# A change to a kernel

A Trainium2 kernel in raw Bass. Each change is traced through the code before it is run; then its result is given, and at the end why.

## The inputs

From the reference program:

~~~python
D_MODEL = 1024
BATCH = 1
SEQ = 1024
DEPTH = 1
ATTN_HEADS = 4
ATTN_QK_DIM = 64
ATTN_V_DIM = 2 * ATTN_QK_DIM
ATTN_WIDTH = ATTN_HEADS * ATTN_V_DIM
QK_COLS = ATTN_HEADS * ATTN_QK_DIM
Q_BLOCK = 128
CONV_WIDTH = D_MODEL // 4
CONV_KERNEL = 31
SSM_WIDTH = D_MODEL // 4
SSM_GROUP = 16
SSM_GROUPS = SSM_WIDTH // SSM_GROUP
SSM_STATE = 64
MIX_WIDTH = ATTN_WIDTH + CONV_WIDTH + SSM_WIDTH
IN_COLS = 4 * QK_COLS + ATTN_WIDTH + 2 * CONV_WIDTH + SSM_WIDTH
REL_BUCKETS = 32
REL_MAX_EXACT = REL_BUCKETS // 2
REL_MAX_DIST = 128
N_EXPERT_GROUPS = 4
EXPERTS_PER_GROUP = 8
N_EXPERTS = N_EXPERT_GROUPS * EXPERTS_PER_GROUP
TOP_K_IN_GROUP = 2
EXPERT_FF = D_MODEL // 2
MOE_BLOCK = 256
RMS_EPS = 1e-6
LN_EPS = 1e-5
kernel_name = "hymba_diffattn_conformer_s5_hmoe"
~~~

The reference program's inputs, by name, type and shape:

~~~text
x: float32 [1, 1024, 1024]
rel_bias: float32 [32, 4]
ln1_g: float32 [1, 1024]
w_in: float32 [1, 1024, 2304]
lam_q1: float32 [1, 64]
lam_k1: float32 [1, 64]
lam_q2: float32 [1, 64]
lam_k2: float32 [1, 64]
subln_g: float32 [1, 128]
conv_w: float32 [1, 31, 256]
conv_b: float32 [1, 256]
conv_ln_g: float32 [1, 256]
conv_ln_b: float32 [1, 256]
ssm_lam_re: float32 [1, 16, 64]
ssm_lam_im: float32 [1, 16, 64]
ssm_log_dt: float32 [1, 16]
ssm_b_re: float32 [1, 16, 64, 16]
ssm_b_im: float32 [1, 16, 64, 16]
ssm_c_re: float32 [1, 16, 16, 64]
ssm_c_im: float32 [1, 16, 16, 64]
ssm_d: float32 [1, 256]
ssm_glu_w: float32 [1, 256, 256]
ssm_glu_b: float32 [1, 256]
w_out: float32 [1, 1024, 1024]
ln2_g: float32 [1, 1024]
group_router_w: float32 [1, 1024, 4]
group_router_b: float32 [1, 4]
expert_router_w: float32 [1, 1024, 32]
expert_router_b: float32 [1, 32]
w_gate: float32 [1, 32, 1024, 512]
w_up: float32 [1, 32, 1024, 512]
w_down: float32 [1, 32, 512, 1024]
final_g: float32 [1024]
~~~

## The kernel

This version passes the check below. Parts that the changes do not touch are left out, as marked.

~~~python
import math
from contextlib import ExitStack
import numpy as np
import concourse.bass as bass
import concourse.mybir as mybir
from concourse.mybir import ActivationFunctionType as ACT
from concourse.mybir import AluOpType as ALU
from concourse.mybir import AxisListType as AX
F32 = mybir.dt.float32
BF16 = mybir.dt.bfloat16
I32 = mybir.dt.int32
U32 = mybir.dt.uint32
P = 128
D = 1024
L = 1024
KD = D // P
NT = L // P
PROWS = 25 + 62
HEADS, DK, DV = 4, 64, 128
CH = 256
# ... lines 21 to 24 left out
NC = L // CHUNK
# ... lines 26 to 28 left out
EXPERTS, EGROUPS, EPG, FF = 32, 4, 8, 512
FK = FF // P
HALF = P // 2
MAXBLK = EXPERTS + 2 * L // HALF
EXTRA = MAXBLK - EXPERTS
AHEAD = 4
NBLK = MAXBLK + AHEAD
SLOTS = 3
SLOT = 3 * KD * FF
# ... lines 38 to 42 left out
ROUND = 12582912.0
PI = 3.1415925
CHUNKS = [(1024, "v"), (2048, "ssm"), (1280, "v"), (1792, "gate"), (1536, "a"),
# ... lines 46 to 53 left out
    return out
UNITS = units()
LAST_UNIT = {c: max(n for n, u in enumerate(UNITS) if u[0] == c) for c in range(len(CHUNKS))}
EARLY_UNITS = len(UNITS) - 2
MISC = ([("conv_to_tok", i) for i in range(4)] + [("ssm_to_ch", i) for i in range(4)]
# ... lines 59 to 65 stand in the diff
    return sum(parts(j) for j in range(k))
def tile_at(k, off):
    t, r = divmod(k - off, HEADS)
    return t if r == 0 and 0 <= t < NT else None
def unit_bank(u):
# ... lines 71 to 73 left out
def build(nc, t):
    with ExitStack() as ctx:
        def sb(name, shape, dt=F32):
            return ctx.enter_context(nc.sbuf_tensor(name, shape, dt))
        def sem(name):
            return ctx.enter_context(nc.semaphore(name))
        x2_dram = nc.dram_tensor("x2_rows", [L, D], F32, kind="Internal").ap()
        band_rows = nc.dram_tensor("band_rows", [HEADS, P, 384], F32, kind="Internal").ap()
        toep_rows = nc.dram_tensor("toep_rows", [GROUPS, GCH, 2 * P], F32, kind="Internal").ap()
        h2_dram = nc.dram_tensor("h2_rows", [L, D], F32, kind="Internal").ap()
        h2_half = h2_dram.rearrange("n (h d) -> (n h) d", h=2)
        x2_half = x2_dram.rearrange("n (h d) -> (n h) d", h=2)
        RD = sb("RD", [P, 8192])
# ... lines 87 to 94 left out
        RG = W[:, 32768:40960]
# ... lines 96 to 99 left out
        mixT = RD[:, :].rearrange("p (k n) -> p k n", k=KD)
# ... lines 101 to 103 left out
        x2 = RG[:, 2048:5120].rearrange("p (t n) -> p t n", t=3)
# ... lines 105 to 108 left out
        convo = RD[:, 4096:6144].rearrange("p (c n) -> p c n", c=2)
# ... lines 110 to 116 left out
        st = [RG[:, 6144:7168], RG[:, 7168:8192], RD[:, 6144:7168], RD[:, 7168:8192]]
# ... lines 118 to 121 left out
        CAR = RD[:, 0:1152].rearrange("p (a t h) -> p a t h", a=PAIRS, t=9)
        CAI = RD[:, 1152:2304].rearrange("p (a t h) -> p a t h", a=PAIRS, t=9)
        VBR = RD[:, 6144:7168].rearrange("p (a i h) -> p a i h", a=PAIRS, i=CHUNK)
        VBI = RD[:, 7168:8192].rearrange("p (a i h) -> p a i h", a=PAIRS, i=CHUNK)
        s0 = 2304
        def scratch(n):
# ... lines 128 to 130 left out
            return RD[:, s0 - n:s0]
# ... lines 132 to 152 left out
        xg = [RD[:, 512 * q:512 * q + 512] for q in range(AHEAD)]
        xgT = RD[:, 2048:2560]
        actT = RD[:, 2560:2816]
        actb = RD[:, 2816:3072]
        yb = [RD[:, 3072:3584], RD[:, 3584:4096]]
        ylast = RD[:, 4096:4608]
        ends = RD[:, 5376:5376 + EXPERTS].bitcast(I32)
        counts_i = RD[:, 5664:5671].bitcast(I32)
        cur = RD[:, 5680:5681].bitcast(U32)
        pdump = RD[:, 5690:5690 + 3 + AHEAD]
        stab = RD[:, 5408:5408 + (1 + SLOTS) * MAXBLK].bitcast(I32).rearrange("p (n b) -> p n b", n=1 + SLOTS)
        down1 = RD[:, 6144:8192].rearrange("p (k n) -> p k n", k=FK)
        upgate1 = W[:, 3 * SLOT:3 * SLOT + KD * FF].rearrange("p (k g n) -> p k g n", k=KD, g=2)
        x3 = W[:, 2 * SLOT:2 * SLOT + NT * D].rearrange("p (t n) -> p t n", t=NT)
        def slot_up(s):
            return W[:, s * SLOT:s * SLOT + KD * FF].rearrange("p (h k n) -> p h k n", h=2, k=KD // 2)
        def slot_gate(s):
            return W[:, s * SLOT + KD * FF:s * SLOT + 2 * KD * FF].rearrange("p (h k n) -> p h k n", h=2, k=KD // 2)
        def slot_down(s):
            return W[:, s * SLOT + 2 * KD * FF:(s + 1) * SLOT].rearrange("p (h k n) -> p h k n", h=2, k=FK // 2)
        r0 = 0
        def route(n):
# ... lines 175 to 177 left out
            return RD[:, r0 - n:r0]
        slot1h = route(2048).rearrange("p (r n) -> p r n", r=16)
        blk1h = route(16 * NBLK).rearrange("p (r n) -> p r n", r=16)
        bval = route(32 * NBLK).rearrange("p (r n v) -> p r n v", r=16, v=2)
        before0 = r0
# ... lines 183 to 190 left out
                          ("gate", 16), ("idx", 16), ("row", 16), ("stp", 16), ("slot", 16), ("tokv", 16)):
            RR[_name] = rr[:, _o:_o + _n]
            _o += _n
        assert _o <= 704
        def rrv(name, n=None):
# ... lines 196 to 201 stand in the diff
        pv = sb("pv", [P, PROWS])
        g1, g2k = pv[:, 0:8], pv[:, 8:16]
        g2e = sb("g2e", [P, KD])
        rw = sb("rw", [P, KD, 36])
        rbias = sb("rbias", [P, 36])
# ... lines 207 to 223 left out
        rstd2 = sb("rstd2", [P, NT])
# ... lines 225 to 235 left out
        logit = gluw[:, :, :].rearrange("p k n -> p (k n)")[:, 0:NT * 36].rearrange("p (t n) -> p t n", t=NT)
        iotai = RG[:, 0:128].bitcast(I32)
        iotaf = sb("iotaf", [P, P])
        padrow = sb("padrow", [P, 1])
        toki = RG[:, 128:136].bitcast(I32)
        tokf = sb("tokf", [P, NT])
        tabi = sb("tabi", [P, NBLK], U32)
        tabg = xr[:, 0:NBLK]
        psum = ctx.enter_context(nc.psum_tensor("psum", [P, 8, 512], F32))
        def bank(i):
            return psum[:, i, :]
# ... lines 247 to 317 left out
        misc_ev = sem("misc_ev")
# ... lines 319 to 326 left out
        x2_ok = sem("x2_ok")
# ... lines 328 to 330 left out
        h2_ok = sem("h2_ok")
        h2_out = sem("h2_out")
        h2T_ps = sem("h2T_ps")
        h2T_half = sem("h2T_half")
        h2T_ok = sem("h2T_ok")
        lg_ps = sem("lg_ps")
        lg_ok = sem("lg_ok")
        gd_ok = sem("gd_ok")
        ge_ok = sem("ge_ok")
        mm_ok = sem("mm_ok")
        rank_ps = sem("rank_ps")
# ... lines 342 to 347 stand in the diff
        cur_c = sem("cur_c")
        ex_cu = sem("ex_cu")
        ex_cd = sem("ex_cd")
        ex_xT = sem("ex_xT")
# ... lines 352 to 371 left out
        g2x = g2e[:, :].rearrange("p (h c) -> p c h", h=2).unsqueeze(3)
        fgb = band[:, :, :].rearrange("p h n -> p (h n)")
        def bc(ap, shape):
            return ap.to_broadcast(shape)
# ... lines 376 to 399 left out
        set_loads = [
# ... lines 401 to 403 left out
            (rbias[:, 0:4], t["group_router_b"].to_broadcast([P, EGROUPS])),
            (rbias[:, 4:36], t["expert_router_b"].to_broadcast([P, EXPERTS])),
# ... lines 406 to 410 left out
        def _(sp):
            def load_chunk(c):
# ... lines 413 to 419 left out
                for q in range(4):
                    col = base + CH * (q % 2) + DK * (q // 2)
                    sp.dma_start(win[:, c % 3, :, DK * q:DK * q + DK], rows[:, :, col:col + DK]).then_inc(win_in[c % 3], 16)
# ... lines 423 to 429 left out
            sp.dma_start(band_rows, bc(brow[:, :].unsqueeze(1), [HEADS, P, 384])).then_inc(band_dram, 16)
# ... lines 431 to 450 left out
            def load_up(p):
                sp.dma_start(slot_up(p % SLOTS), t["w_up"][0, expert(p)].rearrange("(h p k) n -> p h k n", h=2, p=P)).then_inc(wug_in[p % SLOTS], 16)
            def load_gate(p):
                sp.dma_start(slot_gate(p % SLOTS), t["w_gate"][0, expert(p)].rearrange("(h p k) n -> p h k n", h=2, p=P)).then_inc(wug_in[p % SLOTS], 16)
            def load_down(p):
                sp.dma_start(slot_down(p % SLOTS), t["w_down"][0, expert(p)].rearrange("(h p k) n -> p h k n", h=2, p=P)).then_inc(wd_in[p % SLOTS], 16)
# ... lines 457 to 468 left out
            for i in range(NT):
                sp.wait_ge(x2_ok, 2 * i + 2)
                sp.dma_start(x2_dram[i * P:(i + 1) * P, :], x2[:, i % 3, :]).then_inc(x2_out[i % 3], 16)
                if i + 2 < NT:
                    load_x(i + 2)
                sp.wait_ge(h2_ok, i + 1)
                sp.dma_start(h2_dram[i * P:(i + 1) * P, :].rearrange("p (k n) -> p k n", k=KD),
                             mixT[:, :, i * P:(i + 1) * P]).then_inc(h2_out, 16)
# ... lines 477 to 480 left out
                    load_gate(1)
                    load_down(1)
                    sp.dma_start(fgb, t["final_g"].rearrange("(o d) -> o d", o=1).to_broadcast([P, D])).then_inc(fg_in, 16)
            load_up(2)
# ... lines 485 to 490 stand in the diff
                return sp.value_load(ends[0:1, p:p + 1], min_val=1, max_val=MAXBLK)
            gone = {}
            for p in range(SLOTS, EXPERTS + 1):
                if p < EXPERTS:
                    gone[p] = last_of(p - SLOTS)
# ... lines 496 to 498 left out
                if p > SLOTS:
# ... lines 500 to 509 left out
        def _(pool):
            n = [0]
            def link(ins):
                n[0] += 1
                ins.then_inc(pool_c, 1)
                pool.wait_ge(pool_c, n[0])
            link(pool.memset(ident[:, :], 0.0))
            pool.affine_select(out=ident[:, :], in_=ident[:, :], compare_op=ALU.not_equal, fill=1.0, base=0,
# ... lines 518 to 532 left out
            link(pool.tensor_copy(iotaf[:, :], iotai[:, :]))
            link(pool.tensor_copy(tokf[:, :], toki[:, :]))
            link(pool.tensor_scalar(padrow[:, :], tokf[:, 0:1], float(HALF), None, ALU.is_ge))
            pool.tensor_scalar(padrow[:, :], padrow[:, :], 4.0 * L, None, ALU.add).then_inc(const_ok, 1)
            pool.wait_ge(band_in, 16)
            for h in range(HEADS):
                pool.affine_select(out=band[:, h, :], in_=band[:, h, :], compare_op=ALU.is_ge, fill=NEG / SCALE,
# ... lines 540 to 542 left out
            pool.tensor_tensor(uc, uc, bc(dbc.rearrange("p (g h) -> p g h", h=GCH).unsqueeze(2), [P, GROUPS, CHUNK, GCH]), ALU.mult).then_inc(ud_ok, 1)
# ... lines 544 to 546 left out
            for k in range(SCAN_STEPS):
                d = 1 << k
                w = [P, PAIRS, NC - d]
                pr = bc(PDR[:, k, :].unsqueeze(2), w)
                pi = bc(PDI[:, k, :].unsqueeze(2), w)
# ... lines 552 to 557 left out
                pool.tensor_tensor(a[0], a[0], a[1], ALU.subtract)
# ... lines 559 to 567 left out
            def head_scale(i):
# ... lines 569 to 571 left out
                o = mixT[:, 0:HEADS, i * P:(i + 1) * P]
                pool.tensor_tensor(o, o, bc(hrstd[:, :, i].unsqueeze(2), [P, HEADS, DV]), ALU.mult).then_inc(head_o, 1)
            for k in range(ITERS):
                i = tile_at(k, 7)
                if i is not None:
                    head_scale(i)
                i = tile_at(k, 13)
                if i is not None:
                    pool.wait_ge(ms2v_ok, i + 1)
                    pool.tensor_tensor(rstd2[:, i:i + 1], ms2v[:, i:i + 1], mhalf[:, 0:1], ALU.pow).then_inc(rstd2_ok, 1)
            pool.wait_ge(tab_ps, 1)
            pool.wait_ge(h2_out, 16 * NT)
            def gather(b):
                pool.indirect_dma_start(xg[b % AHEAD], None, h2_half,
                                        bass.IndirectOffsetOnAxis(ap=tabi[:, b:b + 1], axis=0),
                                        bounds_check=2 * L - 1, oob_is_err=False).then_inc(gather_in[b % AHEAD], 16)
            def add_rows(rows, y, done):
                pool.indirect_dma_start(x2_half, bass.IndirectOffsetOnAxis(ap=rows, axis=0), y, None,
                                        bounds_check=2 * L - 1, oob_is_err=False, compute_op=ALU.add).then_inc(done, 16)
            def block_io(b):
                pool.wait_ge(ex_xT, b + 1)
                gather(b + AHEAD)
                if b:
                    pool.wait_ge(ex_ye, b)
# ... lines 596 to 604 stand in the diff
                block_io(b)
            more = pool.value_load(counts_i[0:1, 0:1], min_val=0, max_val=EXTRA)
            def extra(k):
                if k < EXTRA:
                    with pool.If(more > k):
                        block_io(EXPERTS + k)
# ... lines 611 to 613 left out
            pool.tensor_copy(cur[:, 0:1], tabi[:, bass.ds(more + (EXPERTS - 1), 1)]).then_inc(cur_c, 1)
            got = [pool.value_load(counts_i[0:1, 1 + n:2 + n], min_val=16, max_val=16 * MAXBLK) for n in range(AHEAD + 2)]
# ... lines 616 to 629 left out
        def _(act):
            n = [0]
            def link(ins):
                n[0] += 1
                ins.then_inc(act_c, 1)
                act.wait_ge(act_c, n[0])
# ... lines 636 to 647 left out
            def evac(u):
                _, kind, i = UNITS[u]
                src = bank(unit_bank(u))
# ... lines 651 to 683 left out
            for i in range(4):
                act.wait_ge(uT_ps, i + 1)
                act.activation(UT[:, 4 * i:4 * i + 4, :].rearrange("p g c -> p (g c)"), bank(i), ACT.Copy).then_inc(uT_ev, 1)
            for i in range(4):
                act.wait_ge(wi_ps, i + 1)
                dst = (WinR, WinI)[i // 2]
                act.activation(dst[:, 4 * (i % 2):4 * (i % 2) + 4, :].rearrange("p a s -> p (a s)"), bank(i), ACT.Copy).then_inc(wi_ev, 1)
# ... lines 691 to 700 left out
            for i in range(4):
                act.wait_ge(vin_ps, i + 1)
                dst = (XR, XI)[i // 2]
                act.activation(dst[:, 4 * (i % 2):4 * (i % 2) + 4, 1:NC],
                               bank(i % 2).rearrange("p (a c) -> p a c", a=4)[:, :, 0:NC - 1], ACT.Copy).then_inc(vin_ev, 1)
# ... lines 706 to 712 left out
            def misc(n):
                kind, i = MISC[n]
                act.wait_ge(misc_ps, n + 1)
                src = bank(misc_bank(n))
                if kind == "conv_to_tok":
                    act.activation(convt[:, 2 * i:2 * i + 2, :].rearrange("p t n -> p (t n)"), src, ACT.Copy).then_inc(misc_ev, 1)
                elif kind == "ssm_to_ch":
                    c, jh = i // 2, i % 2
                    to = gT[:, c, :].rearrange("p (n j) -> p j n", j=CHUNK)[:, 4 * jh:4 * jh + 4, :]
                    act.activation(to, src.rearrange("p (j n) -> p j n", j=4), ACT.Copy).then_inc(misc_ev, 1)
                elif kind == "conv_to_ch":
                    c, half = i // 2, i % 2
                    z = convo[:, c, 512 * half:512 * half + 512]
                    act.activation(z, src, ACT.Identity, bias=lnb[:, c:c + 1], scale=lng[:, c:c + 1]).then_inc(misc_ev, 1)
                    act.wait_ge(misc_ev, n + 1)
                    act.activation(silu[:, i, :], z, ACT.Tanh, scale=0.5).then_inc(silu_t, 1)
                elif kind == "glu":
                    c, half = i // 2, i % 2
                    act.activation(glut[:, c, 512 * half:512 * half + 512], src, ACT.Tanh,
                                   bias=glub[:, c:c + 1], scale=0.5).then_inc(misc_ev, 1)
                else:
                    act.activation(mixT[:, 0:HEADS, i * P:(i + 1) * P], src.rearrange("p (h n) -> p h n", h=HEADS),
                                   ACT.Copy, scale=sg[:, 0:1]).then_inc(misc_ev, 1)
            for n_ in range(4):
                misc(n_)
# ... lines 738 to 742 left out
            for n_ in range(4, 12):
                misc(n_)
# ... lines 745 to 756 left out
            def p_evac(k, part):
# ... lines 758 to 761 left out
                act.activation(pT[k % 2][:, 4 * part:4 * part + n, :].rearrange("p k n -> p (k n)"),
                               bank(4)[:, 0:n * P], ACT.Copy).then_inc(pT_ev, 1)
            def o_evac(k):
                i, h = k // HEADS, k % HEADS
                src = bank(6)[:, 0:P]
# ... lines 767 to 770 left out
                act.activation(mixT[:, h, i * P:(i + 1) * P], src, ACT.Copy, scale=scale)
                act.activation(bank(6)[:, P:2 * P], src, ACT.Square, scale=scale, accum_out=hss[:, h, i:i + 1]).then_inc(head_ss, 1)
            act.wait_ge(conv_ok, 4)
            for k in range(ITERS):
# ... lines 775 to 789 left out
                i = tile_at(k, 8)
                if i is not None:
                    misc(FIRST_HEAD + i)
                i = tile_at(k, 12)
                if i is not None:
                    act.wait_ge(x2_ok, 2 * i + 2)
                    act.activation(mixT[:, :, i * P:(i + 1) * P], x2[:, i % 3, :].rearrange("p (c n) -> p c n", c=KD),
# ... lines 797 to 800 left out
            def tables(b):
                at = slice(b, b + 1) if isinstance(b, int) else bass.ds(b, 1)
                base = act.value_load(stab[0:1, 0, at], min_val=0, max_val=(SLOTS - 1) * SLOT)
                loads = [act.value_load(stab[0:1, 1 + n, at], min_val=1, max_val=EXPERTS) for n in range(SLOTS)]
                return base, [act.snap(v * 16) for v in loads]
            def down_copy(base, loads, used):
                for n in range(SLOTS):
# ... lines 808 to 812 left out
            def silu_gate(b):
                act.wait_ge(ex_u, b)
                act.activation(actb, bank(2)[:, 256:512], ACT.Silu).then_inc(ex_s, 1)
            def actT_evac(done):
                act.wait_ge(ex_aT, done)
                act.activation(actT, bank(1)[:, 0:256], ACT.Copy).then_inc(ex_aTe, 1)
            def y_evac(y, src, b, down, s, scat, done):
                gate = tabg[:, b:b + 1] if isinstance(b, int) else tabg[:, bass.ds(b, 1)]
# ... lines 821 to 824 left out
            def step(j, s):
# ... lines 826 to 831 left out
                if not (isinstance(b, int) and b == 0):
                    y_evac(yb[1 - s], bank(4 + (1 - s)), prev, b, 1 - s,
# ... lines 834 to 836 left out
            act.wait_ge(idx_ok, 1)
            for b in range(4):
                step(b // 2, b % 2)
            with act.Fori(2, EXPERTS // 2) as j:
# ... lines 841 to 843 left out
            def extra(k):
                if k < EXTRA:
                    with act.If(more > k):
                        step((EXPERTS + k) // 2, k % 2)
# ... lines 848 to 850 left out
            y_evac(ylast, bank(6), act.snap(more + (EXPERTS - 1)), act.snap(more + EXPERTS), 0, None, tail_y)
# ... lines 852 to 857 left out
        def _(pe):
            pe.wait_ge(const_ok, 1)
            chunk_seen = [-1]
            def unit(u, k0=0, nk=KD):
                c, kind, i = UNITS[u]
                if chunk_seen[0] != c:
                    chunk_seen[0] = c
                    before = [4 if CHUNKS[b][1] == "qk" else 1 for b in range(c % 3, c + 1, 3)]
                    pe.wait_ge(win_in[c % 3], 16 * sum(before))
# ... lines 867 to 875 left out
                out = bank(unit_bank(u))
                for k in range(k0, k0 + nk):
                    first, last = k == 0, k == KD - 1
                    if kind == "ssm":
                        ins = pe.matmul(out[:, 0:WCH], hT[:, k, i:L:CHUNK], w[:, k, :], start=first, stop=last)
# ... lines 881 to 889 left out
            pe.transpose(psum[:, 7, 0:PROWS], prow, ident[0:PROWS, 0:PROWS]).then_inc(pv_ps, 1)
            for i in range(NT):
# ... lines 892 to 894 left out
                for k in range(KD):
                    ins = pe.transpose(psum[:, 2 * (i % 2) + k // 4, P * (k % 4):P * (k % 4) + P],
                                       xt[:, i, k * P:(k + 1) * P], ident[:, :])
# ... lines 898 to 905 left out
            pe.transpose(psum[:, 1, 0:16], lrow[0:16, :], ident[0:16, 0:16])
            pe.transpose(psum[:, 1, 128:256], crow[:, 0, :], ident[:, :])
            pe.transpose(psum[:, 1, 256:384], crow[:, 1, :], ident[:, :]).then_inc(lrow_ps, 1)
# ... lines 909 to 911 left out
            for g in range(GROUPS):
                ins = pe.transpose(psum[:, g // 4, P * (g % 4):P * (g % 4) + P],
                                   uc[:, g].rearrange("p i h -> p (i h)"), ident[:, :])
# ... lines 915 to 917 left out
            for r, vb in enumerate((VBR, VBI)):
                for a in range(PAIRS):
# ... lines 920 to 922 left out
                    ins = pe.transpose(psum[:, b, P * (a % 4):P * (a % 4) + P],
                                       vb[:, a].rearrange("p i h -> p (i h)"), ident[:, :])
# ... lines 925 to 952 left out
            def misc(n):
                kind, i = MISC[n]
                if n >= 12:
                    pe.wait_ge(misc_ev, n)
                elif n >= 2:
                    pe.wait_ge(misc_ev, n - 1)
                out = bank(misc_bank(n))
                if kind == "conv_to_tok":
                    for k in range(4):
                        tt, c = 2 * i + k // 2, k % 2
                        ins = pe.transpose(out[:, P * k:P * k + P], convo[:, c, tt * P:(tt + 1) * P], ident[:, :])
                elif kind == "ssm_to_ch":
                    pe.wait_ge(gelu_ok, 1)
                    c, jh = i // 2, i % 2
                    for k in range(4):
                        ins = pe.transpose(out[:, P * k:P * k + P], yc[:, 4 * jh + k, c * P:(c + 1) * P], ident[:, :])
                elif kind == "conv_to_ch":
                    pe.wait_ge(ln_ok, 1)
                    c, half = i // 2, i % 2
                    for k in range(4):
                        ins = pe.transpose(out[:, P * k:P * k + P], convt[:, 4 * half + k, c * P:(c + 1) * P], ident[:, :])
                elif kind == "glu":
                    c, half = i // 2, i % 2
                    for k in range(2):
                        ins = pe.matmul(out, gluw[:, k, c * P:(c + 1) * P], gT[:, k, 512 * half:512 * half + 512],
                                        start=k == 0, stop=k == 1)
# ... lines 979 to 985 stand in the diff
            pe.wait_ge(conv_ev, 2)
            for n_ in range(4):
                misc(n_)
            pe.wait_ge(scan_ok, 1)
# ... lines 990 to 1003 left out
            for n_ in range(4, 12):
                misc(n_)
# ... lines 1006 to 1022 left out
            def turn(k, part):
# ... lines 1024 to 1028 left out
                for c in range(4 * part, min(4 * part + 4, i + 1)):
                    ins = pe.transpose(bank(4)[:, P * (c % 4):P * (c % 4) + P], p1[k % 3][:, c * P:(c + 1) * P], ident[:, :])
                ins.then_inc(pT_ps, 1)
            def times_v(k):
# ... lines 1033 to 1036 left out
                for c in range(i + 1):
                    ins = pe.matmul(bank(6)[:, 0:P], pT[k % 2][:, c, :], vtok[:, c, h * DV:(h + 1) * DV],
                                    start=c == 0, stop=c == i)
                ins.then_inc(o_ps, 1)
            def fill(k, part):
                if k < 4:
                    unit(EARLY_UNITS + k // 2, 4 * (k % 2) + 2 * part, 2)
                elif 8 <= k < 8 + 4 * NT:
# ... lines 1045 to 1051 left out
                    if part == 0 and own and half == 0:
                        pe.wait_ge(misc_ev, FIRST_HEAD + i + 1)
                    if part == 0 and not own and 2 * i + half:
                        pe.wait_ge(x2_ok, 2 * i + half)
                    for q in range(2):
                        c = (0 if own else 4) + 2 * part + q
                        ins = pe.matmul(bank(7), mixT[:, c, i * P:(i + 1) * P], wout[:, c, 512 * half:512 * half + 512],
# ... lines 1059 to 1078 stand in the diff
                    ins = pe.matmul(bank(5)[:, 0:36], h2T[:, c, :], rw[:, c, :], start=c == 0, stop=c == KD - 1)
                ins.then_inc(lg_ps, 1)
            for k in range(ITERS):
                if k < NI:
                    scores(k)
# ... lines 1084 to 1090 left out
                    times_v(k - 3)
                if k < 2:
                    misc(12 + 2 * k)
                    misc(13 + 2 * k)
                i = tile_at(k, 8)
# ... lines 1096 to 1105 stand in the diff
            pe.wait_ge(const_ok, 3)
            pe.matmul(bank(0)[:, 0:256], tri[:, :], mbf[:, :, :].rearrange("p t n -> p (t n)"), start=True, stop=False)
            for s in range(1, NT):
                pe.matmul(bank(0)[:, 32 * s:256], onesb[:, :], mbf[:, 0:NT - s, :].rearrange("p t n -> p (t n)"),
                          start=False, stop=s == NT - 1)
            for i in range(NT):
                ins = pe.matmul(bank(1)[:, 0:32], onesb[:, :], mbf[:, i, :], start=i == 0, stop=i == NT - 1)
            ins.then_inc(rank_ps, 1)
            for r in range(16):
                if r % 8 == 0:
                    pe.wait_ge(tab_ok, r // 8 + 1)
# ... lines 1117 to 1122 stand in the diff
                    ins = pe.transpose(bank(0)[:, P * c:P * c + P], xg[q].rearrange("p (n k) -> p k n", k=4)[:, c, :], ident[:, :])
                ins.then_inc(ex_xT, 1)
            def slot_base(b):
                at = slice(b, b + 1) if isinstance(b, int) else bass.ds(b, 1)
                return pe.value_load(stab[0:1, 0, at], min_val=0, max_val=(SLOTS - 1) * SLOT)
            def up_gate(base, part):
                for k in range(4 * part, 4 * part + 4):
                    x = xgT[:, P * (k % 4) + HALF * (k // 4):P * (k % 4) + HALF * (k // 4) + HALF]
                    near = W[:, bass.ds(base + FF * k, 2 * KD * FF)].rearrange("p (g n) -> p g n", g=2)[:, :, 0:FF // 2]
                    pe.matmul(bank(2)[0:HALF].rearrange("p (g n) -> p g n", g=2), x, near, start=k == 0, stop=k == KD - 1)
                    ins = pe.matmul(bank(2)[HALF:P], x, upgate1[:, k].rearrange("p g n -> p (g n)"), start=k == 0, stop=k == KD - 1)
                return ins
            def aT(a):
                pe.wait_ge(ex_a, a)
                for c in range(2):
                    ins = pe.transpose(bank(1)[:, P * c:P * c + P], actb.rearrange("p (n k) -> p k n", k=2)[:, c, :], ident[:, :])
# ... lines 1139 to 1150 left out
            def step(j, q):
# ... lines 1152 to 1162 left out
                up_gate(base, 0)
                if not first:
                    aT(b)
                pe.wait_ge(ex_cu, full)
                up_gate(base, 1).then_inc(ex_u, 1)
# ... lines 1168 to 1175 stand in the diff
                for q in range(4):
                    step(j, q)
            more = pe.value_load(counts_i[0:1, 0:1], min_val=0, max_val=EXTRA)
            def extra(k):
                if k < EXTRA:
                    with pe.If(more > k):
                        step((EXPERTS + k) // 4, k % 4)
# ... lines 1183 to 1185 left out
            total, last = pe.snap(more + EXPERTS), pe.snap(more + (EXPERTS - 1))
            aT(total)
            down(bank(6), last, total, None)
        @block.vector
        def _(dve):
            n = [0]
            def link(ins):
                n[0] += 1
                ins.then_inc(dve_c, 1)
                dve.wait_ge(dve_c, n[0])
# ... lines 1196 to 1202 left out
            def hT_evac(i):
                dve.wait_ge(xT_ps, i + 1)
                for b in range(2):
                    dve.tensor_tensor(hT[:, 4 * b:4 * b + 4, i * P:(i + 1) * P],
                                      bank(2 * (i % 2) + b).rearrange("p (k n) -> p k n", k=4),
                                      bc(g1[:, 4 * b:4 * b + 4].unsqueeze(2), [P, 4, P]), ALU.mult).then_inc(hT_ok, 1)
# ... lines 1209 to 1226 left out
            link(dve.tensor_tensor(lam[:, 0:1], lam[:, 3:4], lam[:, 2:3], ALU.subtract))
            dve.tensor_scalar(lam[:, 1:2], lam[:, 0:1], LAM_INIT, None, ALU.subtract).then_inc(lam_ok, 1)
# ... lines 1229 to 1231 left out
            link(dve.tensor_scalar(sv[:, 10, :], sv[:, 9, :], 1.0 / (2.0 * math.pi), ROUND, ALU.mult, ALU.add))
            link(dve.tensor_scalar(sv[:, 10, :], sv[:, 10, :], ROUND, None, ALU.subtract))
# ... lines 1234 to 1246 left out
            link(dve.tensor_scalar(sv[:, 15, :], PWR[:, 1, :], 1.0, None, ALU.subtract))
# ... lines 1248 to 1252 left out
            link(dve.tensor_tensor(sv[:, 21, :], sv[:, 18, :], sv[:, 19, :], ALU.subtract))
            dve.tensor_tensor(sv[:, 22, :], sv[:, 20, :], sv[:, 13, :], ALU.mult)
            link(dve.tensor_tensor(sv[:, 23, :], sv[:, 21, :], sv[:, 13, :], ALU.mult))
            def cmul(outr, outi, ar, ai, br, bi, t1, t2, t3, t4, neg=False):
# ... lines 1257 to 1260 left out
                dve.tensor_tensor(outr, t1, t2, ALU.add if neg else ALU.subtract)
                link(dve.tensor_tensor(outi, t3, t4, ALU.subtract if neg else ALU.add))
# ... lines 1263 to 1265 left out
            for base in (1, 2, 4):
                w = [P, base, PAIRS]
                cmul(PWR[:, base + 1:2 * base + 1, :], PWI[:, base + 1:2 * base + 1, :],
                     bc(PWR[:, base:base + 1, :], w), bc(PWI[:, base:base + 1, :], w),
# ... lines 1270 to 1277 left out
            cmul(BBR, BBI, bc(sv[:, 22, :].unsqueeze(2), w), bc(sv[:, 23, :].unsqueeze(2), w), bre, bim, *tb)
# ... lines 1279 to 1284 left out
            cmul(VBR, VBI, bc(RVR.rearrange("p t a -> p a t").unsqueeze(3), w), bc(RVI.rearrange("p t a -> p a t").unsqueeze(3), w),
                 bc(BBR.unsqueeze(2), w), bc(BBI.unsqueeze(2), w), *tv)
            dve.tensor_copy(sv[:, 20, :], sv[:, 22, :]).then_inc(vb_ok, 1)
            cmul(CAR[:, :, 1:9, :], CAI[:, :, 1:9, :],
                 bc(PWR[:, 1:9, :].rearrange("p t a -> p a t").unsqueeze(3), w),
                 bc(PWI[:, 1:9, :].rearrange("p t a -> p a t").unsqueeze(3), w),
                 bc(CAR[:, :, 0:1, :], w), bc(CAI[:, :, 0:1, :], w), *tv, neg=True)
# ... lines 1292 to 1298 left out
            for j in range(TAPS - 1, -1, -1):
                s = TAPS - 1 - j
                for c in range(2):
# ... lines 1302 to 1304 left out
                    else:
                        dve.wait_ge(tap_c, 2 * s - 1 + c)
                        ins = dve.scalar_tensor_tensor(acc[:, s:L], convh[:, c, 0:L - s], convw[:, c, j:j + 1],
                                                       acc[:, s:L], ALU.mult, ALU.add)
                    ins.then_inc(tap_c if s < TAPS - 1 else conv_ps, 1)
            dve.wait_ge(misc_ev, 4)
# ... lines 1311 to 1317 left out
            def y_add(half):
                dve.wait_ge(y_ps, half + 1)
                for r in range(2):
                    src = bank(2 * r + half).rearrange("p (g j h) -> p j g h", g=4, j=CHUNK)
# ... lines 1322 to 1327 left out
            for i in range(NT):
                ins = dve.tensor_scalar(convt[:, i, :], convt[:, i, :], lnmv[:, i, 0:1], lnr[:, i:i + 1],
                                        ALU.subtract, ALU.mult)
# ... lines 1331 to 1339 left out
            def stats(k, m):
# ... lines 1341 to 1354 left out
                if far:
                    link(dve.tensor_reduce(st_[:, 1:2], S[:, 0:far], AX.X, ALU.max))
                    ins = dve.scalar_tensor_tensor(st_[:, 2:3], st_[:, 1:2], -SCALE, st_[:, 0:1], ALU.mult, ALU.min)
                ins.then_inc(nm_ok, 1)
            def combine(k):
                nk = (k // HEADS + 1) * P
                both = smx[:, k % 2]
                dve.wait_ge(e_ok, 2 * k + 2)
                if nk > 256:
                    link(dve.tensor_tensor(both[:, :, 4:5], both[:, :, 4:5], both[:, :, 5:6], ALU.add))
                link(dve.reciprocal(rl[:, k % 8, :].unsqueeze(2), both[:, :, 4:5]))
                link(dve.scalar_tensor_tensor(both[:, 0, 6:7], rl[:, k % 8, 1:2], lam[:, 1:2], both[:, 0, 4:5], ALU.mult, ALU.mult))
                a, b = p1[k % 3][:, 0:nk], p2[k % 2][:, 0:nk]
                dve.scalar_tensor_tensor(a, b, both[:, 0, 6:7], a, ALU.mult, ALU.add).then_inc(p_ok, 1)
            def x2_half(i, half):
                cols = slice(512 * half, 512 * half + 512)
                dve.wait_ge(proj_ps, 2 * i + half + 1)
                if half == 0:
                    dve.wait_ge(xa_in[i % 2], 16 * (i // 2 + 1))
# ... lines 1374 to 1380 stand in the diff
                dve.tensor_tensor(h2T[:, 4 * b:4 * b + 4, :], bank(5).rearrange("p (k n) -> p k n", k=4),
                                  bc(g2k[:, 4 * b:4 * b + 4].unsqueeze(2), [P, 4, P]), ALU.mult).then_inc((h2T_half, h2T_ok)[b], 1)
            for k in range(ITERS):
                for half in range(2):
                    i = tile_at(k, 10 + 2 * half)
                    if i is not None:
                        x2_half(i, half)
                i = tile_at(k, 13)
# ... lines 1389 to 1394 left out
                if k == 3:
                    dve.wait_ge(misc_ev, FIRST_HEAD)
                    gl = RG[:, 2048:4096]
                    link(dve.tensor_scalar(gl, gl, 0.5, 0.5, ALU.mult, ALU.add))
                    dve.tensor_tensor(RD[:, 6144:8192], RG[:, 4096:6144], gl, ALU.mult).then_inc(ssm_ok, 1)
                    dve.wait_ge(ssm_ok, 1)
                i = tile_at(k, 7)
# ... lines 1402 to 1405 left out
                    combine(k - 1)
                i = tile_at(k, 13)
                if i is not None:
                    dve.wait_ge(rstd2_ok, i + 1)
# ... lines 1410 to 1422 stand in the diff
            dve.wait_ge(h2_out, 16 * NT)
            dve.wait_ge(const_ok, 4)
            g8, mx8, e8, me8 = (rrv(x, 64).rearrange("p (t n) -> p t n", t=NT) for x in ("g8", "mx8", "e8", "me8"))
            gi8 = rrv("gi8").bitcast(U32).rearrange("p (t n) -> p t n", t=NT)
# ... lines 1427 to 1437 left out
            link(dve.tensor_copy(g8[:, :, 0:4], logit[:, :, 0:4]))
# ... lines 1439 to 1443 left out
            dve.tensor_tensor(gdif, logit[:, :, 0:4], bc(mx8[:, :, 0:1], [P, NT, 4]), ALU.subtract)
            for r in range(2):
                ins = dve.tensor_scalar(tokv[:, 8 * r:8 * r + 8], tokf[:, :], 2.0, 2.0 * L * r - 4.0 * L, ALU.mult, ALU.add)
            link(ins)
            link(dve.tensor_copy(gix.unsqueeze(2), gi8[:, :, 0:1]))
            link(dve.tensor_tensor(goh, bc(gix.unsqueeze(2), [P, NT, 4]), bc(iotaf[:, 0:4].unsqueeze(1), [P, NT, 4]), ALU.is_equal))
            es4 = esel.rearrange("p (t g n) -> p t g n", t=NT, g=4)
            link(dve.tensor_tensor(es4, logit[:, :, 4:36].rearrange("p t (g n) -> p t g n", g=4),
                                   bc(goh.unsqueeze(3), [P, NT, 4, 8]), ALU.mult))
            link(dve.tensor_reduce(e8, es4.rearrange("p t g n -> p t n g"), AX.X, ALU.add))
# ... lines 1454 to 1456 left out
            dve.tensor_tensor(edif.unsqueeze(2), me8[:, :, 1:2], me8[:, :, 0:1], ALU.subtract).then_inc(gd_ok, 1)
# ... lines 1458 to 1460 left out
            for r in range(2):
                link(dve.tensor_copy(idx[:, r, :].unsqueeze(2), ei8[:, :, r:r + 1]))
                link(dve.scalar_tensor_tensor(idx[:, r, :], idx[:, r, :], float(EGROUPS), gix, ALU.mult, ALU.add))
            idx16 = idx.rearrange("p r t -> p (r t)")
            link(dve.tensor_tensor(MM, bc(idx16.unsqueeze(2), [P, 16, 32]), bc(iotaf[:, 0:32].unsqueeze(1), [P, 16, 32]), ALU.is_equal))
            dve.tensor_tensor(mbf, MM[:, 0:8, :], MM[:, 8:16, :], ALU.add).then_inc(mm_ok, 1)
            dve.wait_ge(ge_ok, 1)
            dve.tensor_reduce(gsum, gexp, AX.X, ALU.add)
# ... lines 1469 to 1473 left out
            dve.tensor_copy(RK[:, :, :].rearrange("p t n -> p (t n)"), bank(0)[:, 0:256])
            cnt, nb, bend, bs, ones = (ovt[:, 32 * q:32 * q + 32] for q in range(5))
            dve.memset(ones, 1.0)
            link(dve.tensor_copy(cnt, bank(1)[:, 0:32]))
            link(dve.tensor_scalar(nb, cnt, HALF / 2 - 0.5, 1.0 / HALF, ALU.add, ALU.mult))
            link(dve.tensor_scalar(nb, nb, ROUND, ROUND, ALU.add, ALU.subtract))
            link(dve.tensor_scalar(nb, nb, 1.0, None, ALU.max))
            link(dve.tensor_tensor_scan(bend, ones, nb, 0.0, ALU.mult, ALU.add))
            link(dve.tensor_tensor(bs, bend, nb, ALU.subtract))
            RK2 = RK[:, :, :]
            link(dve.scalar_tensor_tensor(RK2, bc(bs.unsqueeze(1), [P, NT, 32]), float(HALF), RK2, ALU.mult, ALU.add))
# ... lines 1485 to 1487 left out
            link(dve.tensor_reduce(row, MP, AX.X, ALU.add))
            link(dve.tensor_scalar(stp, row, HALF / 2 - 0.5, 1.0 / HALF, ALU.subtract, ALU.mult))
            link(dve.tensor_scalar(stp, stp, ROUND, ROUND, ALU.add, ALU.subtract))
            link(dve.scalar_tensor_tensor(slot, stp, -float(HALF), row, ALU.mult, ALU.add))
            gates = gate.rearrange("p r t -> p (r t)")
            for r in range(2):
                c = slice(8 * r, 8 * r + 8)
                dve.tensor_tensor(slot1h[:, c, 0:HALF], bc(slot[:, c].unsqueeze(2), [P, 8, HALF]), bc(iotaf[:, 0:HALF].unsqueeze(1), [P, 8, HALF]), ALU.is_equal)
                dve.tensor_tensor(slot1h[:, c, HALF:P], bc(slot[:, c].unsqueeze(2), [P, 8, HALF]), bc(iotaf[:, 0:HALF].unsqueeze(1), [P, 8, HALF]), ALU.is_equal)
# ... lines 1497 to 1533 stand in the diff
                loads = [dve.value_load(stab[0:1, 1 + n, at], min_val=1, max_val=EXPERTS) for n in range(SLOTS)]
                return base, [dve.snap(v * 32) for v in loads]
            def act_mul(done):
                dve.wait_ge(ex_s, done)
                dve.tensor_tensor(actb, bank(2)[:, 0:256], actb, ALU.mult).then_inc(ex_a, 1)
            def step(j, s):
# ... lines 1540 to 1546 left out
                for n in range(SLOTS):
                    dve.wait_ge(wug_in[n], loads[n])
                if not first:
                    dve.wait_ge(ex_u, b)
                src = W[:, bass.ds(base, 2 * KD * FF)].rearrange("p (g k n) -> p g k n", g=2, k=KD)[:, :, :, FF // 2:FF]
                dst = upgate1.rearrange("p k g n -> p g k n")
                dve.tensor_copy(dst[:, :, 0:4], src[:, :, 0:4]).then_inc(ex_cu, 1)
                dve.wait_ge(ex_xT, b1)
                dve.tensor_tensor(xgT.rearrange("p (c h n) -> p c h n", c=4, h=2), bank(0).rearrange("p (c h n) -> p c h n", c=4, h=2),
                                  bc(g2x, [P, 4, 2, HALF]), ALU.mult).then_inc(ex_xTe, 1)
                dve.tensor_copy(dst[:, :, 4:8], src[:, :, 4:8]).then_inc(ex_cu, 1)
            step(0, 0)
            step(0, 1)
            with dve.Fori(1, EXPERTS // 2) as j:
                for s in range(2):
                    step(j, s)
            more = dve.value_load(counts_i[0:1, 0:1], min_val=0, max_val=EXTRA)
            def extra(k):
                if k < EXTRA:
                    with dve.If(more > k):
                        step((EXPERTS + k) // 2, k % 2)
# ... lines 1568 to 1570 left out
            act_mul(dve.snap(more + EXPERTS))
# ... lines 1572 to 1592 left out
def kernel(**inputs):
# ... lines 1594 to 1602 left out
    t["out"] = nc.dram_tensor("out", (1, L, D), F32, kind="ExternalOutput").ap()
# ... lines 1604 to 1606 left out
~~~

## The check

Each version is built for the chip and then run in the instruction-level simulator with its race detector on. The run must end, and the outputs must be finite and agree with the reference within bounds. A version can fail by a data race, a semaphore race, a deadlock, NaN or inf, wrong values, a read of memory that it has not written, or a refusal by the build. The simulator fills memory that was never written with NaN and refuses most reads of bytes that still belong to an earlier tile.

## Change 1, to the kernel above

~~~diff
--- before.py
+++ after.py
@@ -59,7 +59,7 @@
         + [("conv_to_ch", i) for i in range(4)] + [("glu", i) for i in range(4)] + [("head", i) for i in range(NT)])
 FIRST_HEAD = MISC.index(("head", 0))
 NI = HEADS * NT
-ITERS = 4 * (NT - 1) + 18
+ITERS = 4 * (NT - 1) + 16
 def parts(k):
     return 1 if k // HEADS < 4 else 2
 def parts_before(k):
@@ -196,6 +196,7 @@
             return RR[name]
         mbf = route(128).bitcast(BF16).rearrange("p (t n) -> p t n", t=NT)
         ovt = route(448)
+        col = ovt[:, 204:214]
         ident = sb("ident", [P, P])
         tri = sb("tri", [P, P], BF16)
         onesb = sb("onesb", [P, P], BF16)
@@ -342,6 +343,9 @@
         tab_ok = sem("tab_ok")
         tab_ps = sem("tab_ps")
         idx_ok = sem("idx_ok")
+        ids_ok = sem("ids_ok")
+        col_ok = sem("col_ok")
+        col_ps = sem("col_ps")
         wug_in = [sem(f"wug_in{i}") for i in range(SLOTS)]
         wd_in = [sem(f"wd_in{i}") for i in range(SLOTS)]
         gather_in = [sem(f"gather_in{i}") for i in range(AHEAD)]
@@ -485,6 +489,7 @@
             load_gate(2)
             for s in range(3):
                 sp.wait_ge(x2_out[s], 16 * ((NT - 1 - s) // 3 + 1))
+            sp.wait_ge(h2T_ps, 2 * NT)
             load_down(2)
             sp.wait_ge(idx_ok, 1)
             def last_of(p):
@@ -596,9 +601,10 @@
                     if b >= 2:
                         pool.wait_ge(scat_out[b % 2], 16 * (b // 2))
                     add_rows(tabi[:, b - 1:b], yb[(b - 1) % 2], scat_out[(b - 1) % 2])
-            pool.wait_ge(idx_ok, 1)
+            pool.wait_ge(ids_ok, 1)
             for b in range(AHEAD):
                 gather(b)
+            pool.wait_ge(idx_ok, 1)
             for s in range(3):
                 pool.wait_ge(x2_out[s], 16 * ((NT - 1 - s) // 3 + 1))
             for b in range(EXPERTS):
@@ -979,7 +985,7 @@
                 else:
                     pe.wait_ge(head_o, i + 1)
                     if i >= 2:
-                        pe.wait_ge(h2T_ok, i - 1)
+                        pe.wait_ge(lg_ok, i - 1)
                     for h in range(HEADS):
                         ins = pe.transpose(out[:, P * h:P * h + P], mixT[:, h, i * P:(i + 1) * P], ident[:, :])
                 ins.then_inc(misc_ps, 1)
@@ -1059,20 +1065,19 @@
                                         start=c == 4, stop=c == 3)
                     if own and part == 1:
                         ins.then_inc(proj_ps, 1)
-            def h2_turn(i, b):
+            def x2_turn(i, b):
                 if b == 0:
-                    pe.wait_ge(h2_ok, i + 1)
+                    pe.wait_ge(x2_ok, 2 * i + 2)
                     pe.wait_ge(misc_ev, FIRST_HEAD + min(i + 2, NT))
                 else:
                     pe.wait_ge(h2T_half, i + 1)
                 if i:
                     pe.wait_ge(lg_ok, i)
                 for c in range(4):
-                    ins = pe.transpose(bank(5)[:, P * c:P * c + P], mixT[:, 4 * b + c, i * P:(i + 1) * P], ident[:, :])
+                    ins = pe.transpose(bank(5)[:, P * c:P * c + P], x2[:, i % 3, P * (4 * b + c):P * (4 * b + c) + P], ident[:, :])
                 ins.then_inc(h2T_ps, 1)
             def logits(i):
                 pe.wait_ge(h2T_ok, i + 1)
-                pe.wait_ge(misc_ev, FIRST_HEAD + min(i + 3, NT))
                 if i == 0:
                     pe.wait_ge(rw_in, 32)
                 for c in range(KD):
@@ -1096,10 +1101,10 @@
                 if i is not None:
                     misc(FIRST_HEAD + i)
                 for b in range(2):
-                    i = tile_at(k, 14 + b)
+                    i = tile_at(k, 13 + b)
                     if i is not None:
-                        h2_turn(i, b)
-                i = tile_at(k, 17)
+                        x2_turn(i, b)
+                i = tile_at(k, 15)
                 if i is not None:
                     logits(i)
             pe.wait_ge(mm_ok, 1)
@@ -1117,6 +1122,11 @@
                 ins = pe.matmul(bank(2)[:, 0:2 * NBLK], slot1h[:, r, :], bval[:, r].rearrange("p n v -> p (n v)"),
                                 start=r == 0, stop=r == 15)
             ins.then_inc(tab_ps, 1)
+            pe.wait_ge(col_ok, 1)
+            for n_ in range(1 + SLOTS):
+                ins = pe.matmul(bank(7)[0:1, MAXBLK * n_:MAXBLK * (n_ + 1)], col[0:MAXBLK, n_:n_ + 1], ident[0:MAXBLK, 0:MAXBLK],
+                                start=True, stop=True)
+            ins.then_inc(col_ps, 1)
             def xT(q, got):
                 pe.wait_ge(gather_in[q], got)
                 for c in range(4):
@@ -1168,8 +1178,8 @@
                 xT((q + 1) % AHEAD, got)
                 if not first:
                     down(bank(4 + (1 - q % 2)), prev, b, None if isinstance(freed, int) and freed <= 0 else freed)
+            xT(0, 16)
             pe.wait_ge(idx_ok, 1)
-            xT(0, 16)
             for b in range(4):
                 step(0, b)
             with pe.Fori(1, EXPERTS // 4) as j:
@@ -1374,7 +1384,7 @@
                     if i >= 3:
                         dve.wait_ge(x2_out[i % 3], 16 * (i // 3))
                 dve.tensor_tensor(x2[:, i % 3, cols], bank(7), xa[:, i % 2, cols], ALU.add).then_inc(x2_ok, 1)
-            def h2_turned(i, b):
+            def x2_turned(i, b):
                 dve.wait_ge(h2T_ps, 2 * i + b + 1)
                 if i and b == 0:
                     dve.wait_ge(lg_ok, i)
@@ -1410,13 +1420,13 @@
                     dve.tensor_scalar(mixT[:, :, i * P:(i + 1) * P], x2[:, i % 3, :].rearrange("p (c n) -> p c n", c=KD),
                                       rstd2[:, i:i + 1], None, ALU.mult).then_inc(h2_ok, 1)
                 for b in range(2):
-                    i = tile_at(k, 14 + b)
+                    i = tile_at(k, 13 + b)
                     if i is not None:
-                        h2_turned(i, b)
-                i = tile_at(k, 17)
+                        x2_turned(i, b)
+                i = tile_at(k, 15)
                 if i is not None:
                     dve.wait_ge(lg_ps, i + 1)
-                    dve.tensor_tensor(logit[:, i, :], bank(5)[:, 0:36], rbias[:, :], ALU.add).then_inc(lg_ok, 1)
+                    dve.scalar_tensor_tensor(logit[:, i, :], bank(5)[:, 0:36], rstd2[:, i:i + 1], rbias[:, :], ALU.mult, ALU.add).then_inc(lg_ok, 1)
             for s in range(3):
                 dve.wait_ge(x2_out[s], 16 * ((NT - 1 - s) // 3 + 1))
             dve.wait_ge(lg_ok, NT)
@@ -1497,37 +1507,38 @@
                 link(dve.tensor_tensor(blk1h[:, c], bc(stp[:, c].unsqueeze(2), [P, 8, NBLK]), bc(iotaf[:, 0:NBLK].unsqueeze(1), [P, 8, NBLK]), ALU.is_equal))
                 dve.tensor_tensor(bval[:, c, :, 0], blk1h[:, c], bc(tokv[:, c].unsqueeze(2), [P, 8, NBLK]), ALU.mult)
                 dve.tensor_tensor(bval[:, c, :, 1], blk1h[:, c], bc(gates[:, c].unsqueeze(2), [P, 8, NBLK]), ALU.mult).then_inc(tab_ok, 1)
+            below = ovt[:, 170:202]
+            pos, third = col[:, 4:5], col[:, 5:6]
+            link(dve.tensor_scalar(below, bend, tokf[:, 0:1], None, ALU.is_le))
+            link(dve.tensor_reduce(pos, below, AX.X, ALU.add))
+            link(dve.tensor_scalar(pos, pos, float(EXPERTS - 1), None, ALU.min))
+            dve.tensor_scalar(third, pos, 1.0, 1.0 / SLOTS, ALU.subtract, ALU.mult)
+            dve.tensor_scalar(col[:, 2:3], pos, 1.0, 1.0 / SLOTS, ALU.add, ALU.mult)
+            link(dve.tensor_scalar(col[:, 3:4], pos, 1.0 / SLOTS, None, ALU.mult))
+            dve.tensor_scalar(third, third, ROUND, ROUND, ALU.add, ALU.subtract)
+            link(dve.tensor_scalar(col[:, 2:4], col[:, 2:4], ROUND, ROUND, ALU.add, ALU.subtract))
+            dve.tensor_scalar(col[:, 2:4], col[:, 2:4], 1.0, None, ALU.max)
+            dve.tensor_scalar(col[:, 1:2], third, 1.0, None, ALU.add)
+            link(dve.scalar_tensor_tensor(third, third, -float(SLOTS), pos, ALU.mult, ALU.add))
+            dve.tensor_scalar(col[:, 0:1], third, float(SLOT), None, ALU.mult).then_inc(col_ok, 1)
+            dve.wait_ge(tab_ps, 1)
+            tab = bank(2)[:, 0:2 * NBLK].rearrange("p (n v) -> p v n", v=2)
+            both = RD[:, 0:2 * NBLK].rearrange("p (n b) -> p n b", n=2)
+            link(dve.tensor_scalar(both[:, 1, :], tab[:, 0, :], padrow[:, 0:1], None, ALU.add))
+            link(dve.tensor_scalar(both[:, 0, :], both[:, 1, :], 2.0 * L - 0.5, -2.0 * L, ALU.is_ge, ALU.mult))
+            dve.tensor_tensor(tabi[:, :], both[:, 0, :], both[:, 1, :], ALU.add).then_inc(ids_ok, 1)
             nn = ovt[:, 160:166]
             dve.tensor_tensor(nn[:, 0:4], bc(bend[:, 31:32], [P, 4]), iotaf[:, 0:4], ALU.subtract)
             link(dve.scalar_tensor_tensor(nn[:, 4:6], iotaf[:, 2:4], -1.0, bc(bend[:, 31:32], [P, 2]), ALU.mult, ALU.add))
             dve.tensor_scalar(nn[:, 0:4], nn[:, 0:4], 7.0 - 1.5, 0.25, ALU.add, ALU.mult)
             link(dve.tensor_scalar(nn[:, 4:6], nn[:, 4:6], 2.0 - 0.5, 0.5, ALU.add, ALU.mult))
             link(dve.tensor_scalar(nn, nn, ROUND, ROUND, ALU.add, ALU.subtract))
-            pos, third = ovt[:, 170:170 + MAXBLK], ovt[:, 240:240 + MAXBLK]
-            lds = ovt[:, 310:310 + 2 * MAXBLK].rearrange("p (n b) -> p n b", n=2)
-            before = RD[:, before0:before0 + MAXBLK * EXPERTS].rearrange("p (b n) -> p b n", b=MAXBLK)
-            link(dve.tensor_tensor(before, bc(bend.unsqueeze(1), [P, MAXBLK, EXPERTS]), bc(iotaf[:, 0:MAXBLK].unsqueeze(2), [P, MAXBLK, EXPERTS]), ALU.is_le))
-            link(dve.tensor_reduce(pos, before, AX.X, ALU.add))
-            link(dve.tensor_scalar(pos, pos, float(EXPERTS - 1), None, ALU.min))
             dve.tensor_copy(ends, bend)
             dve.tensor_scalar(counts_i[:, 1:7], nn, 16.0, None, ALU.mult)
             dve.tensor_scalar(counts_i[:, 0:1], bend[:, 31:32], float(EXPERTS), None, ALU.subtract)
-            link(dve.tensor_scalar(third, pos, 1.0, 1.0 / SLOTS, ALU.subtract, ALU.mult))
-            link(dve.tensor_scalar(third, third, ROUND, ROUND, ALU.add, ALU.subtract))
-            dve.tensor_scalar(stab[:, 1, :], third, 1.0, None, ALU.add)
-            link(dve.scalar_tensor_tensor(third, third, -float(SLOTS), pos, ALU.mult, ALU.add))
-            dve.tensor_scalar(stab[:, 0, :], third, float(SLOT), None, ALU.mult)
-            dve.tensor_scalar(lds[:, 0, :], pos, 1.0, 1.0 / SLOTS, ALU.add, ALU.mult)
-            link(dve.tensor_scalar(lds[:, 1, :], pos, 1.0 / SLOTS, None, ALU.mult))
-            link(dve.tensor_scalar(lds, lds, ROUND, ROUND, ALU.add, ALU.subtract))
-            link(dve.tensor_scalar(stab[:, 2:4, :], lds, 1.0, None, ALU.max))
-            dve.wait_ge(tab_ps, 1)
-            tab = bank(2)[:, 0:2 * NBLK].rearrange("p (n v) -> p v n", v=2)
-            both = RD[:, 0:2 * NBLK].rearrange("p (n b) -> p n b", n=2)
-            link(dve.tensor_scalar(both[:, 1, :], tab[:, 0, :], padrow[:, 0:1], None, ALU.add))
-            link(dve.tensor_scalar(both[:, 0, :], both[:, 1, :], 2.0 * L - 0.5, -2.0 * L, ALU.is_ge, ALU.mult))
-            dve.tensor_tensor(tabi[:, :], both[:, 0, :], both[:, 1, :], ALU.add)
-            dve.tensor_copy(tabg[:, :], tab[:, 1, :]).then_inc(idx_ok, 1)
+            dve.tensor_copy(tabg[:, :], tab[:, 1, :])
+            dve.wait_ge(col_ps, 1)
+            dve.tensor_copy(stab[0:1].rearrange("p n b -> p (n b)"), bank(7)[0:1, 0:(1 + SLOTS) * MAXBLK]).then_inc(idx_ok, 1)
             def tables(b):
                 at = slice(b, b + 1) if isinstance(b, int) else bass.ds(b, 1)
                 base = dve.value_load(stab[0:1, 0, at], min_val=0, max_val=(SLOTS - 1) * SLOT)
~~~

### Trace

**Step 1. The hunks, in order.**
- `ITERS` drops from `4*(NT-1)+18` to `+16`, that is 46 to 44.
- `col = ovt[:, 204:214]` is a new name inside `ovt` (448 wide).
- Semaphores `ids_ok`, `col_ok`, `col_ps` are new.
- SP waits `h2T_ps` 16 before `load_down(2)`.
- Pool issues the first four gathers after `ids_ok`, then waits `idx_ok`.
- PE `misc` for a head waits `lg_ok, i - 1` in place of `h2T_ok`.
- PE `x2_turn` transposes `x2` instead of `mixT`. `logits` drops a `misc_ev` wait, and the stages move to 13, 14 and 15.
- PE adds four matmuls into bank 7 (`col_ps`), and `xT(0, 16)` moves ahead of `idx_ok`.
- DVE follows the new stages, and `rstd2` is applied to the logits.
- DVE builds the table as a column (`below`, `col`), computes `tabi` early (`ids_ok`), and finally copies bank 7 to `stab` (`idx_ok`).

**Step 2. Is the logit arithmetic unchanged?** Before, `x2*rstd2` was transposed, scaled by `g2k` and multiplied by `rw`. Now `x2` is, and `scalar_tensor_tensor(..., rstd2[:, i:i+1], rbias, mult, add)` restores the per-token factor. The token is the output partition of the logits, so a `[P,1]` scalar fits. DVE waited `rstd2_ok, i + 1` at stage 13, before stage 15. Only one tensor input is in PSUM, so the operands are legal.

**Step 3. Loop ends.** The last tile is 7: 28+13=41, 28+14=42, 28+15=43. With `ITERS` 44, k reaches 43. All tiles run.

**Step 4. Bank 5, if the heads share it (`unit_bank` and `misc_bank` are left out).**
- Tile 0: head 1 at k=12, `x2_turn(0,0)` at 13 with `misc_ev` FIRST_HEAD+2, b=1 at 14 after `h2T_half` 1, logits at 15 after `h2T_ok` 1, head 2 at 16 after `lg_ok` 1.
- Tile 3: head 4 at 24, turns at 25 and 26, logits at 27, head 5 at 28 after `lg_ok` 4.
- Tile 7: turns at 41 and 42 with `misc_ev` FIRST_HEAD+8, logits at 43.

No head falls between `x2_turn(i,0)` and `logits(i)`, so the turn's own `misc_ev` wait already covers every head issued before `logits(i)`.

**Step 5. Can this order deadlock?** PE at 4i+16 waits for DVE's `lg_ok` i+1, issued at DVE iteration 4i+15, which needs `lg_ps` from PE at 4i+15. The old head wait on `h2T_ok` i+1 also reached back to DVE iteration 4i+15. `x2_turn(i,0)` at 4i+13 waits `x2_ok` 2i+2, which DVE gives at 4i+12. No cycle appears in the printed waits.

**Step 6. Is an `x2` slot overwritten while PE reads it?** `x2_half(i+3, 0)` runs on DVE at 4i+22. DVE waited `h2T_ps` 2i+2 at 4i+14, so slot reuse is ordered. After the loop, `slot_down(2)` is W[32768:36864] and `x2` is W[34816:37888]. These overlap, and the added `sp.wait_ge(h2T_ps, 2 * NT)` orders that load. `h2T` itself is guarded by DVE's `lg_ok, i`.

**Step 7. Early gathers.** `xg` is RD[0:2048], the range of `slot1h` and `both` (RD[0:136]). Pool waited `tab_ps` (PE finished with `slot1h`) and `ids_ok`, attached to the instruction that reads `both` last and writes `tabi`. The rest of the gather path is unchanged: `h2_out` 128 was waited for earlier. The scatter-add still sits behind `idx_ok` and `x2_out`.

**Step 8. Early `xT(0, 16)`.** It writes bank 0. DVE's read of bank 0 into `RK` precedes `tab_ok`, which PE waited for. `gather_in[0]` 16 covers `xg[0]`. Bank 2, still read for `tabg`, is written by PE only after `idx_ok`.

**Step 9. The column.** MAXBLK is 32+32=64. `below[p]` compares `bend` with `tokf[p,0]`, which is p, as the `padrow` line implies. Row b then holds the number of ends at or below b, as before. Columns 204:214, `below` 170:202 and `nn` 160:166 are disjoint. The rounding of `third` follows a `link` on a later DVE instruction, and the last `link` precedes `col_ok`, so all four columns have landed. In the matmul K=64, M=1, N=64, giving out[0,b]=col[b,n]. Four one-matmul groups take disjoint columns of bank 7, 256 in all; a later clear touches bits only, as the Trainium skill's PSUM page states. The largest value, 24576, is representable exactly. PE waits `col_ok`, DVE waits `col_ps`, and neither wait is circular.

**Step 10. Who reads `stab`, and after what?** The new final write is:
`dve.tensor_copy(stab[0:1]..., bank(7)...).then_inc(idx_ok, 1)`.
SP, PE, Pool and ACT wait `idx_ok`. DVE also reads it: `step(0, 0)` reaches `tables(b)`, which executes `dve.value_load(stab[0:1, 0, at], ...)` and three more loads. Is there a wait on DVE between the copy and that load? The removed code wrote `stab` rows 0 and 1 unlinked, but followed them with linked operations, and finished with `link(dve.tensor_scalar(stab[:, 2:4, :], lds, ...))`. Every `stab` byte had therefore landed before DVE went on. The removed block takes those links away.

In the new text the copy is not wrapped in `link`, and only function definitions stand between it and `step(0, 0)`. No `dve.wait_ge(idx_ok, 1)` is printed. Seven lines of `step` are left out; they are unchanged, and the old code had no need there for such a wait.

**Step 11. Does queue order close it?** The Trainium skill's VectorE page says the drain does not make a same-engine read-after-write safe and that a semaphore is required. Its PSUM page adds that the sequencer waits only for earlier instructions to be dispatched, not completed. A register load from SBUF can thus meet the copy in flight. `ends` and `counts_i` escape this: `wait_ge(col_ps, 1)` does not cover them, but DVE's read of `counts_i` comes much later, after semaphore waits on the steps' work.

**Step 12. Weighing.** The loop shift, `x2` reuse, early gathers and column arithmetic all close. The remaining fault is DVE's unordered read of its own last `stab` write, met at `step(0, 0)` on every schedule. The forecast is a reported data race on RD[5408:5664] in partition 0, unless an unseen line of `step` waits for `idx_ok`.

Verdict before the run: it fails with a data race (chance of passing: 24 in 100).

### Result

The version failed with a data race.

~~~text
RaceCondition: Single-core race (core 0)
READ(RD) without proper synchronization with prior op WRITE(RD) which is DVE instruction #770, but this READ is only synchronized with DVE instructions through #765.
Prior Instruction I-13268 : DVE TensorCopy wait:S[col_ps]>=1 out=[dt.int32@RD_set+5408:[[8192, 1], [1, 256]]] in=[dt.float32@psum_set+3584:[[4096, 1], [1, 256]]]  update:S[idx_ok]++1
Current Instruction I-13270 : DVE TensorLoad out=[R[DVE_tmp_load_RD_13269]] in=[dt.int32@RD_set+5408:[[8192, 1], [1, 1]]] 
~~~

## Trying a fix

Step 10 already found this fault. The message's prior write is DVE #770, the `TensorCopy` from bank 7 to RD 5408 that raises `idx_ok`. The current instruction I-13270 is a DVE `TensorLoad` of that address, ordered only through #765. DVE must wait on `idx_ok` before any table load.

~~~diff
--- before.py
+++ after.py
@@ -1540,4 +1540,5 @@
             dve.wait_ge(col_ps, 1)
             dve.tensor_copy(stab[0:1].rearrange("p n b -> p (n b)"), bank(7)[0:1, 0:(1 + SLOTS) * MAXBLK]).then_inc(idx_ok, 1)
+            dve.wait_ge(idx_ok, 1)
             def tables(b):
                 at = slice(b, b + 1) if isinstance(b, int) else bass.ds(b, 1)
~~~

`idx_ok` rises when the copy completes, so the added wait orders every later DVE load of `stab`, and of the earlier `counts_i`, behind its write. The copy needs only `col_ps`, already waited for, so no cycle arises and no count changes. What remains is a fault hidden so far: an overlap of `ovt` with a left-out view, a race in the expert steps, or a routing choice flipped by the new rounding of the logits. None shows in the printed lines. Chance of passing: 88 in 100.

The patched version passed the check.

The pass confirms that one wait on `idx_ok` closes the reported pair and that no further fault shows in the simulator; the patched version was not run on a chip. It cures the fault. DVE needs the finished table there anyway, so the patch gives up no overlap that the code could use, and it keeps the whole change. The same line just before `step(0, 0)` would serve, since only definitions lie between.

## Why change 1 failed

The DVE's own drain after each instruction does not make a same-engine read after a write safe, by the Trainium skill's VectorE page, so this load needed a wait or an explicit drain behind the copy; its PSUM page says that the sequencer waits for dispatch, not completion. Before the change, the `link` around the last `stab` write gave DVE that order, for the earlier `stab` writes too. `wait_ge(col_ps, 1)` stands ahead of the new copy and waits on PE, so it cannot. A chip could load a stale weight base or load count (not run).

The trace in hindsight. The forecast was right, and by the true cause. Step 10 decided it by listing the links that left with the removed block and finding none after the new copy; step 11 gave the rule. Recounted, these hold: 46 to 44 iterations, `MAXBLK` 64, `both` 136 wide, `stab` RD[5408:5664], `slot_down(2)` W[32768:36864], `x2` W[34816:37888], largest entry 24576.

Step 4 rested on left-out bank functions, and step 10 on seven unseen lines of `step`. The failing run settles the latter: no wait there ahead of the load covers the copy. The patched version's pass fits the closings of steps 2 to 9 in the simulator, though it tested none of those hunks alone.

To carry over. When a block that writes a table is moved or rebuilt and its completion semaphore is meant for other engines, check that the writing engine itself waits for that write before its own reads of the table, register loads included, and list the linked instructions that left with the old block.
